# A change to a kernel

A Trainium2 kernel in Tile. Each change is traced through the code before it is run; then its result is given, and at the end why.

## The inputs

From the reference program:

~~~python
D_MODEL = 1024
BATCH = 1
SEQ = 256
DEPTH = 1
MEM_LEN = 256
EPS = 1e-6
NEG_INF = -1e30
BIG = 1e30
GLA_HEADS = 4
GLA_DK = 64
GLA_DV = 128
GLA_RANK = 16
GLA_TAU = 16.0
GLA_CHUNK = 64
NSA_HEADS = 8
NSA_KV_GROUPS = 2
NSA_HPG = NSA_HEADS // NSA_KV_GROUPS
NSA_DH = 64
CMP_BLOCK = 32
CMP_STRIDE = 16
CMP_HIDDEN = 128
SLC_BLOCK = 64
SLC_TOPK = 16
WINDOW = 512
Q_BLOCK = 128
REL_BUCKETS = 32
REL_MAX_DIST = 2048
XA_HEADS = 4
XA_DH = D_MODEL // XA_HEADS
PEER_HEADS = 8
PEER_NKEYS = 128
PEER_EXPERTS = PEER_NKEYS * PEER_NKEYS
PEER_TOPK = 16
PEER_DKEY = 128
PEER_TOKEN_CHUNK = 128
IN_SIZES = (GLA_HEADS * GLA_DK, GLA_HEADS * GLA_DK, GLA_HEADS * GLA_DV, GLA_HEADS * GLA_DV, GLA_RANK,
            NSA_HEADS * NSA_DH,
            NSA_KV_GROUPS * NSA_DH, NSA_KV_GROUPS * NSA_DH,
            NSA_KV_GROUPS * NSA_DH, NSA_KV_GROUPS * NSA_DH,
            NSA_KV_GROUPS * NSA_DH, NSA_KV_GROUPS * NSA_DH,
            NSA_HEADS * 3)
IN_COLS = sum(IN_SIZES)
~~~

The reference program's inputs, by name, type and shape:

~~~text
x: float32 [1, 256, 1024]
mem: float32 [1, 256, 1024]
rel_bias: float32 [32, 8]
norm_mix: float32 [1, 1024]
w_in: float32 [1, 1024, 2856]
gla_gate_w2: float32 [1, 16, 256]
gla_gate_b: float32 [1, 256]
gla_out_norm: float32 [1, 128]
cmp_pos_k: float32 [1, 32, 64]
cmp_pos_v: float32 [1, 32, 64]
cmp_k_w1: float32 [1, 2048, 128]
cmp_k_w2: float32 [1, 128, 64]
cmp_v_w1: float32 [1, 2048, 128]
cmp_v_w2: float32 [1, 128, 64]
w_out: float32 [1, 1024, 1024]
norm_xattn: float32 [1, 1024]
norm_mem: float32 [1, 1024]
xa_wq: float32 [1, 1024, 1024]
xa_wk: float32 [1, 1024, 1024]
xa_wv: float32 [1, 1024, 1024]
xa_wo: float32 [1, 1024, 1024]
norm_ffn: float32 [1, 1024]
peer_wq: float32 [1, 1024, 1024]
peer_subkeys: float32 [1, 8, 2, 128, 64]
peer_down: float32 [1, 16384, 1024]
peer_up: float32 [1, 16384, 1024]
norm_final: float32 [1024]
~~~

## The kernel

This version passes the check below. Parts that the changes do not touch are left out, as marked.

~~~python
from contextlib import ExitStack, nullcontext
import numpy as np
import concourse.bass as bass
import concourse.tile as tile
from concourse import mybir
from concourse._compat import with_exitstack
FT = mybir.dt.float32
FR = mybir.dt.float32r
BF = mybir.dt.bfloat16
I32 = mybir.dt.int32
U32 = mybir.dt.uint32
AF = mybir.ActivationFunctionType
OP = mybir.AluOpType
AX = mybir.AxisListType
T, D, M = 256, 1024, 256
EPS = 1e-6
NEG = -1e30
NLV = 7
NJ = 128
HALF = NJ // 2
LO_AT, KEY_AT = 20, 33
SIZES = (256, 256, 512, 512, 16, 512, 128, 128, 128, 128, 128, 128, 24)
OFF = [0]
for _n in SIZES:
    OFF.append(OFF[-1] + _n)
GQ, GK, GV, GR, GLR, NQ, KC, VC, KS, VS, KW, VW, NG = OFF[:13]
NTOK = 296
BUCKET = list(range(16)) + [16, 22, 30, 40, 54, 73, 99, 134, 182, 246, 332, 450, 609, 825, 1117, 1513]
def bucket_of(n):
    return sum(1 for s in BUCKET[1:] if n >= s)
def constants():
# ... lines 32 to 35 left out
    for l in range(NLV):
# ... lines 37 to 44 left out
        second = [c for c in range(128) if c % par >= h]
        for i, c in enumerate(second):
            m0 = c // par * par + h
            mask[m0 - h:m0, l, i] = 1.0
# ... lines 49 to 55 left out
    for d in range(-255, 256):
        if d >= 0:
            u[bucket_of(d), 255 - d] = 1.0
        else:
            u[32, 255 - d] = NEG
    return eye, np.ascontiguousarray(cst, np.float32), u, lev
C_J, C_MASK = 0, 128
C_ANY = C_MASK + NLV * 64
C_BLK = C_ANY + 2
C_N = C_BLK + 8
@with_exitstack
def body(ctx: ExitStack, tc, a, out, dbg=None):
    nc = tc.nc
    V, S, P, TE = nc.vector, nc.scalar, nc.gpsimd, nc.tensor
    dbg = dbg or {}
    def pool(c, name, bufs=1, **k):
        return c.enter_context(tc.tile_pool(name=name, bufs=bufs, **k))
    keep = pool(ctx, "keep")
    edge = pool(ctx, "edge", side="right")
    edge.tile([128, 8], FT, name="margin")
    stream = pool(ctx, "stream", side="right")
    tmp = pool(ctx, "tmp")
    dram = pool(ctx, "dram", space=bass.MemoryType.DRAM)
    psum = pool(ctx, "psum", space=bass.MemoryType.PSUM)
    def bank(p, tag, bufs):
        return p.tile([128, 512], FT, name=tag, tag=tag, bufs=bufs)
# ... lines 82 to 85 left out
    def show(name, ap):
        if name in dbg:
            nc.sync.dma_start(dbg[name], ap)
    EXPLN = "natural_log_exp_and_others"
    S.preload_act_table_set(EXPLN)
    ident = keep.tile([128, 128], FT, name="ident")
    xh = keep.tile([128, 8, T], FR, name="xh")
    xl = keep.tile([128, 8, T], FR, name="xl")
# ... lines 94 to 97 left out
    def t16(shape, name, dt=FT):
        return fp.tile(shape, dt, name=name, tag="t16")
    def s2(shape, name, dt=FT):
        return fp.tile(shape, dt, name=name, tag="s2", bufs=6)
    xs = t16([128, 2, 2, D], "xs")
    x0, sc = xs[:, 0], xs[:, 1]
    grow = fp.tile([1, D + 128], FT, name="grow", tag="oh")
    for t in range(2):
        for f in range(2):
            nc.sync.dma_start(x0[:, t, f * 512:(f + 1) * 512], xv[:, t, f * 512:(f + 1) * 512])
            if t == 0 and f:
                nc.sync.dma_start(grow[:, :D], a["gammas"][0:1])
    nc.sync.dma_start(ident, a["ident"])
    def split(src, hi, lo, eng=None, hold=()):
        last["hi"] = S.activation(hi, src, AF.Copy)
        with behind(*hold):
            last["lo"] = (eng or V).tensor_sub(lo, src, hi.bitcast(FT))
    def weights(src, c, n, eng=None, hold=()):
        raw = stream.tile([128, c * n], FT, name="raw", tag="raw", bufs=4)
        nc.sync.dma_start(raw, src)
        hi = stream.tile([128, c * n], FR, name="whi", tag="whi", bufs=3)
        lo = stream.tile([128, c * n], FR, name="wlo", tag="wlo", bufs=3)
        split(raw, hi, lo, eng, hold)
        return hi.rearrange("p (c n) -> p c n", c=c), lo.rearrange("p (c n) -> p c n", c=c)
    last = {}
    def mm3(o, lh, ll, rh, rl, start, stop):
        TE.matmul(o, lh, rh, start=start, stop=False)
        TE.matmul(o, lh, rl, start=False, stop=False)
        last["mm"] = TE.matmul(o, ll, rh, start=False, stop=stop)
    def rstd_of(late, early):
        b, v, r, q = (tmp.tile([128, 1], FT, name=f"r{i}", tag=f"r{i}", bufs=2) for i in range(4))
        V.tensor_scalar(b, early, 1.0 / D, EPS, op0=OP.mult, op1=OP.add)
        S.activation(r, late, AF.Ln, bias=b, scale=1.0 / D)
        V.scalar_tensor_tensor(v, late, 1.0 / D, b, op0=OP.mult, op1=OP.add)
        last["exp"] = S.activation(r, r, AF.Exp, scale=-0.5)
        V.scalar_tensor_tensor(q, r, -0.5, r, op0=OP.mult, op1=OP.mult)
        V.tensor_scalar(q, q, v, 1.5, op0=OP.mult, op1=OP.add)
        last["r"] = V.tensor_mul(r, r, q)
        return r
    def square(src, sc, t, f, ssq):
        w = slice(f * 512, (f + 1) * 512)
        S.activation(sc[:, t, w], src[:, t, w], AF.Square, accum_out=ssq[:, t, f:f + 1])
    def sums():
        return tmp.tile([128, 2, 2], FT, name="ssq", tag="ssq", bufs=2)
    def gamma(i):
        g = stream.tile([128, D], FT, name="raw", tag="raw", bufs=4)
        nc.sync.dma_start(g, a["gammas"][i:i + 1].to_broadcast([128, D]))
        return g
    def behind(*ins):
        c = ExitStack()
        for i in ins:
            c.enter_context(tc.issue_after(i))
        return c
    def norm_t(src, r, y, gam, hi, lo, ps, t, hold=(), hold_split=()):
        ts_ = slice(t * 128, (t + 1) * 128)
        for f in range(2):
            n = slice(f * 512, (f + 1) * 512)
            with behind(*hold):
                g = gam[f] if isinstance(gam, list) else gam[:, n]
                V.scalar_tensor_tensor(y[:, t, n], src[:, t, n], r, g, op0=OP.mult, op1=OP.mult)
            p = ps[f % len(ps)]().rearrange("p (c t) -> p c t", c=4)
            for c in range(4):
                k = 4 * f + c
                TE.transpose(p[:, c], y[:, t, k * 128:(k + 1) * 128], ident)
            for c in range(0, 4, 2):
                k = slice(4 * f + c, 4 * f + c + 2)
                with behind(*hold_split):
                    split(p[:, c:c + 2], hi[:, k, ts_], lo[:, k, ts_])
    def proj_t(src, hi, lo, eng=None):
        wh, wl = weights(src, 8, 128, eng)
        p = pj()[:, :T]
        for c in range(8):
            mm3(p, wh[:, c], wl[:, c], hi[:, c], lo[:, c], c == 0, c == 7)
        return p
    def proj_n(src, hi, lo, n, outs, q, eng=None, hold=()):
        wh, wl = weights(src[q], 2, n, eng, hold)
        for c in range(2):
            k = 2 * q + c
            for t in range(2):
                s = slice(t * 128, (t + 1) * 128)
                mm3(outs[t], hi[:, k, s], lo[:, k, s], wh[:, c], wl[:, c], k == 0, k == 7)
    def residual(src, hi, lo, gam, ps):
        o = [[pj() for _ in range(2)], [po() for _ in range(2)]]
        for q in range(3):
            for f in range(2):
                proj_n(src[f], hi, lo, 512, o[f], q)
        w = [weights(src[f][3], 2, 512) for f in range(2)]
        ssq = sums()
        gam = gamma(gam)
        sc = t16([128, 4, D], "sc")
        for t in range(2):
            for f in range(2):
                for c in range(2):
                    k = 6 + c
                    s = slice(t * 128, (t + 1) * 128)
                    mm3(o[f][t], hi[:, k, s], lo[:, k, s], w[f][0][:, c], w[f][1][:, c], False, k == 7)
                n = slice(f * 512, (f + 1) * 512)
                add = V.tensor_add(h[:, t, n], h[:, t, n], o[f][t])
                square(h, sc, t, f, ssq)
        r, exps = [], []
        for t in range(2):
            r.append(rstd_of(ssq[:, t, 1:2], ssq[:, t, 0:1]))
            exps.append(last["exp"].ins)
        scale = (exps[1], last["r"].ins)
        for t in range(2):
            norm_t(h, r[t], sc, gam, xh, xl, ps, t, () if t else (add.ins,), scale)
        return last["hi"].ins
    ssq = sums()
    one = grow[:, D:]
    V.memset(one, 1.0)
    gam = [pn() for _ in range(2)]
    for f in range(2):
        TE.matmul(gam[f], one, grow[:, f * 512:(f + 1) * 512], start=True, stop=True)
    for t in range(2):
        square(x0, sc, t, 0, ssq)
        V.tensor_tensor_reduce(sc[:, t, 512:], x0[:, t, 512:], x0[:, t, 512:], 1.0, 0.0, OP.mult, OP.add,
                               ssq[:, t, 1:2])
        r = rstd_of(ssq[:, t, 1:2], ssq[:, t, 0:1])
        norm_t(x0, r, sc, gam, xh, xl, [pa, po], t)
    scaled = last["r"].ins
    show("xh", xh.bitcast(FT))
    mh = fp.tile([128, 8, M], FR, name="sh", tag="sh")
    ml = fp.tile([128, 8, M], FR, name="sl", tag="sl")
    kcs = fp.tile([128, 2, 2, T], FT, name="kcs", tag="kh")
    mix = ExitStack()
    mx = pool(mix, "mx")
    gw2 = mx.tile([17, 256], FT, name="gw2")
    nc.sync.dma_start(gw2[:16], a["gla_gate_w2"])
    nc.sync.dma_start(gw2[16:], a["gla_gate_b"])
    onesd = mx.tile([128, 128], FT, name="onesd")
    P.memset(onesd, 1.0 / 128)
    o = [pj()[:, :NTOK] for _ in range(2)]
    for q in range(4):
        proj_n(a["w_tok"], xh, xl, NTOK, o, q, P, () if q else (scaled,))
    tok = mx.tile([128, 2, NTOK], FT, name="tok")
    for t in range(2):
        S.activation(tok[:, t], o[t], AF.Copy)
    cst = mx.tile([128, C_N], FT, name="cst")
    nc.sync.dma_start(cst, a["cst"])
    lev = fp.tile([128, 9, 128], FT, name="lev", tag="ol")
# ... lines 238 to 240 left out
    for i in range(2):
        p = proj_t(a["w_t"][i], xh, xl)
        S.activation(qT[:, i], p, AF.Copy, scale=0.125)
    for i in range(2):
        p = proj_t(a["w_t"][2 + i], xh, xl)
        S.activation(kT[:, i], p, AF.Copy)
    levr = mx.tile([128, 9, 128], FR, name="levr")
    V.tensor_copy(levr, lev)
    p = pa()
    for t in range(2):
        TE.transpose(p[:16, t * 128:(t + 1) * 128], tok[:, t, 280:296], ident)
    glr = mx.tile([17, 256], FT, name="glr")
    V.memset(glr, 1.0)
# ... lines 254 to 258 left out
    e = s2([128, 512], "e")
    V.tensor_scalar(e, p, -1.0, None, op0=OP.mult)
    V.tensor_tensor(e, e, p, op=OP.min)
    S.activation(e, e, AF.Exp)
    S.activation(e, e, AF.Ln, bias=1.0)
    V.scalar_tensor_tensor(e, p, 0.0, e, op0=OP.min, op1=OP.subtract)
# ... lines 265 to 276 left out
    ldram = dram.tile([8, 512], FT, name="ldram")
    nc.sync.dma_start(ldram[:, :511], line[:, :511])
    hank = fp.tile([128, 8, 256], FT, name="kl", tag="kl")
    nc.sync.dma_start(hank, bass.AP(tensor=ldram.tensor, offset=ldram.offset, ap=[[1, 128], [512, 8], [1, 256]]))
    Ad = mx.tile([128, 8, 128], FT, name="Ad")
    A01 = mx.tile([128, 4, 128], FT, name="A01")
    p = [pa().rearrange("p (x t) -> p x t", x=4) for _ in range(2)]
    for d in range(2):
        for t in range(2):
            for r in range(2):
                rows = slice(64 * r, 64 * r + 64)
                s = slice(t * 128, (t + 1) * 128)
                TE.matmul(p[r][:, 2 * d + t], kT[rows, d, s], qT[rows, d, s], start=True, stop=True)
    for r in range(2):
        V.tensor_mul(Ad[:, r::2], p[r], ident[:, None, :].to_broadcast([128, 4, 128]))
    mask = cst[:, C_MASK:C_ANY].rearrange("p (l c) -> p l c", l=NLV).bitcast(U32)
    E = t16([128, 2, 2, 8, 128], "E")
    for d in range(2):
        for t in range(2):
            w = slice(t * 256 + d * 128, t * 256 + d * 128 + 128)
            for i in range(2):
                p = pa()
                for l_, o, n in ((0, 0, 4),) if i == 0 else ((4, 0, 3), (7 + t, 3, 1)):
                    ov = p.rearrange("p (l t) -> p l t", l=4)[:, o:o + n]
                    TE.matmul(ov, lah[:, w], levr[:, l_:l_ + n], start=True, stop=False)
                    TE.matmul(ov, lal[:, w], levr[:, l_:l_ + n], start=False, stop=True)
                S.activation(E[:, d, t, 4 * i:4 * i + 4], p.rearrange("p (l t) -> p l t", l=4), AF.Exp)
    B = fp.tile([128, 2, 2, NLV, 64], FT, name="B", tag="oh")
# ... lines 305 to 307 left out
        qv = qT.rearrange("p d (t b s w) -> p (d t) b s w", t=2, s=2, w=hw)
# ... lines 309 to 332 left out
    mt, sc = ms[:, 0], ms[:, 1]
    nc.sync.dma_start(mt, a["mem"].rearrange("(t p) d -> p t d", p=128))
    ssq = sums()
# ... lines 336 to 342 left out
    bias = fp.tile([128, 8, 256], FT, name="bias", tag="h8")
# ... lines 344 to 347 left out
    hid = [mx.tile([128, 2, 16], FT, name=f"hid{i}") for i in range(2)]
    w2 = [mx.tile([128, 128], FT, name=f"w2{i}") for i in range(2)]
    for i, n in enumerate("kv"):
        R = mx.tile([128, 16, 31], FT, name="R", bufs=2)
        pos = mx.tile([128, 16], FT, name="pos", bufs=2)
# ... lines 353 to 368 left out
        w1 = fp.tile([128, 16, 128], FT, name="w1", tag="vl" if i else "vh")
# ... lines 370 to 376 left out
        cb = mx.tile([128, 1], FT, name="cb", bufs=2)
        V.tensor_copy(cb, p[:, 30:31])
        xx = mx.tile([128, 30], FT, name="xx", bufs=2)
        V.tensor_scalar(xx, p[:, :30], cb, None, op0=OP.add)
        yy = mx.tile([128, 30], FT, name="yy", bufs=2)
        V.tensor_mul(yy, xx, xx)
        V.tensor_scalar(yy, yy, 0.044715, 1.0, op0=OP.mult, op1=OP.add)
        V.tensor_mul(yy, yy, xx)
        S.activation(yy, yy, AF.Exp, scale=-2.0 * 0.7978845608028654)
        V.tensor_scalar(yy, yy, 1e30, 1.0, op0=OP.min, op1=OP.add)
# ... lines 387 to 390 left out
    sk = [mx.tile([128, 16 + T], FT, name="sk0"), mx.tile([128, T], FT, name="sk1")]
    p = pn()[:, :32]
    TE.matmul(p, w2[0], hid[0], start=True, stop=True)
# ... lines 394 to 396 left out
    hr = mx.tile([128, 2, 4, 16], FT, name="hr")
# ... lines 398 to 400 left out
    vblk = mx.tile([128, 8, 64], FT, name="vblk")
    V.tensor_tensor(vblk, p[:, None, :].to_broadcast([128, 8, 64]),
                    cst[:, C_BLK:C_N, None].to_broadcast([128, 8, 64]), op=OP.mult)
    nq = mx.tile([128, 4, T], FT, name="nq")
# ... lines 405 to 410 left out
    gt = mx.tile([128, 2, 8, 3], FT, name="gt")
    gts = tok[:, :, 256:280].rearrange("p t (h b) -> p t h b", b=3)
    S.activation(gt, gts, AF.Exp, scale=-1.0)
    V.tensor_scalar(gt, gt, 1e30, 1.0, op0=OP.min, op1=OP.add)
# ... lines 415 to 417 left out
    on = mx.tile([128, 2, 512], FT, name="on")
    for t in range(2):
        ts_ = slice(t * 128, (t + 1) * 128)
# ... lines 421 to 423 left out
        Z = mx.tile([128, 8, 3], FT, name="Z", bufs=2)
        mx_ = mx.tile([128, 8, 2], FT, name="mx_", bufs=2)
        cb_ = mx.tile([128, 8, 16], FT, name="cb_", bufs=2)
        V.memset(cb_, -NEG)
        pob = [po() for _ in range(2)]
        for m in range(4):
# ... lines 430 to 439 left out
            for g in range(2):
                pe = s2([128, 2, 256], "pe")[:, :, :ns]
                pes.append(pe)
                hd = 4 * g + m
                V.tensor_tensor_reduce(pe[:, 0], pA[g][:, 16:16 + ns], bias[:, hd, 256 - ns:], 1.0, 3e38, OP.add, OP.min,
                                       mx_[:, hd, 0:1])
                V.tensor_tensor(cb_[:, hd, :nv], pA[g][:, :nv], bias[:, hd, o:o + 16 * (nv - 1) + 1:16], op=OP.add)
            for g in range(2):
                hd = 4 * g + m
                V.tensor_tensor_reduce(pes[g][:, 1], pS[g], bias[:, hd, 256 - ns:], 1.0, 3e38, OP.add, OP.min,
                                       mx_[:, hd, 1:2])
            for g in range(2):
                hd, pe = 4 * g + m, pes[g]
                for b in range(2):
                    S.activation(pe[:, b], pe[:, b], AF.Exp, bias=mx_[:, hd, b:b + 1], scale=-1.0,
                                 accum_out=Z[:, hd, 1 + b:2 + b])
            pts = []
            for g in range(2):
                pe = pes[g]
                pT = pn()
                for b in range(2):
                    for k in range(t + 1):
                        i = b * (t + 1) + k
                        TE.transpose(pT[:, i * 128:(i + 1) * 128], pe[:, b, k * 128:(k + 1) * 128], ident)
                pt_ = s2([128, 512], "pt_")
                n = 2 * (t + 1) * 128
                if g:
                    S.activation(pt_[:, :n], pT[:, :n], AF.Copy)
                else:
                    V.tensor_copy(pt_[:, :n], pT[:, :n])
                pts.append(pt_)
            for g in range(2):
                hd = 4 * g + m
# ... lines 473 to 478 left out
        cm = mx.tile([128, 8], FT, name="cm", bufs=2)
        V.tensor_reduce(cm, cb_[:, :, :15], op=OP.min, axis=AX.X)
        V.tensor_tensor(cb_, cb_, cm[:, :, None].to_broadcast([128, 8, 16]), op=OP.subtract)
        S.activation(cb_, cb_, AF.Exp, scale=-1.0)
        V.memset(cb_[:, :, 15:], 0.0)
        V.tensor_reduce(Z[:, :, 0], cb_, op=OP.add, axis=AX.X)
        p = pn()
        TE.transpose(p[:, :128], cb_.rearrange("p h n -> p (h n)"), ident)
        pcT = mx.tile([128, 128], FT, name="pcT", bufs=2)
        V.tensor_copy(pcT, p[:, :128])
# ... lines 489 to 491 left out
        TE.matmul(p, pcT, vblk, start=True, stop=True)
        V.tensor_tensor(ov, p.rearrange("p (h d) -> p h d", h=8), Z[:, :, 0:1].to_broadcast([128, 8, 64]),
                        op=OP.mult)
        V.reciprocal(Z[:, :, 1:], Z[:, :, 1:])
        V.tensor_mul(Z[:, :, 1:], Z[:, :, 1:], gt[:, t, :, 1:])
        for b in range(2):
            o3 = s2([128, 8, 64], "o3")
            V.tensor_tensor(o3, pob[b].rearrange("p (h d) -> p h d", h=8),
                            Z[:, :, 1 + b:2 + b].to_broadcast([128, 8, 64]), op=OP.mult)
            V.tensor_add(ov, ov, o3)
    show("on", on)
    gon = mx.tile([128, 1], FT, name="gon")
    nc.sync.dma_start(gon, a["gla_out_norm"])
    gv = mx.tile([128, 2, 512], FT, name="gv")
    o = [pj() for _ in range(2)]
    for q in range(4):
        proj_n(a["w_gv"], xh, xl, 512, o, q, P, () if q else (compressed,))
    for t in range(2):
        S.activation(gv[:, t], o[t], AF.Copy)
    gr = mx.tile([128, 4, T], FT, name="gr")
    for i in range(4):
        p = proj_t(a["w_t"][4 + i], xh, xl, P)
        eg = mx.tile([128, T], FT, name="eg", bufs=2)
        S.activation(eg, p, AF.Exp, scale=-1.0)
        V.tensor_scalar(eg, eg, 1e30, 1.0, op0=OP.min, op1=OP.add)
        V.reciprocal(eg, eg)
        V.tensor_mul(gr[:, i], p, eg)
    oh = fp.tile([128, 8, T], FR, name="oh", tag="oh")
    ol = fp.tile([128, 8, T], FR, name="ol", tag="ol")
    os_ = t16([128, 4, 4, T], "os_")
    orr, og, oq, osq = (os_[:, i] for i in range(4))
    for hp in range(2):
        p = pa().rearrange("p (h t) -> p h t", h=2)
        for j in range(2):
            hd = 2 * hp + j
            vs_ = slice(hd * 128, (hd + 1) * 128)
            TE.matmul(p[:, j, :128], gv[:, 0, vs_], Ad[:, 4 * hp + j], start=True, stop=True)
            TE.matmul(p[:, j, 128:], gv[:, 0, vs_], A01[:, 2 * hp + j], start=True, stop=False)
            TE.matmul(p[:, j, 128:], gv[:, 1, vs_], Ad[:, 4 * hp + 2 + j], start=False, stop=True)
        w = slice(2 * hp, 2 * hp + 2)
        S.activation(osq[:, w], p, AF.Square)
        V.tensor_copy(og[:, w], p)
    ov = osq.rearrange("p h t -> p (h t)")
    for hp in range(2):
        p = pa()
        w = slice(512 * hp, 512 * hp + 512)
        TE.matmul(p, onesd, ov[:, w], start=True, stop=True)
        V.tensor_scalar(ov[:, w], p, EPS, None, op0=OP.add)
    rv = orr.rearrange("p h t -> p (h t)")
    qv = oq.rearrange("p h t -> p (h t)")
    S.activation(rv, ov, AF.Ln)
    S.activation(rv, rv, AF.Exp, scale=-0.5)
    V.tensor_mul(qv, rv, rv)
    V.scalar_tensor_tensor(qv, qv, -0.5, ov, op0=OP.mult, op1=OP.mult)
    V.scalar_tensor_tensor(rv, qv, 1.5, rv, op0=OP.add, op1=OP.mult)
    gvw = og.rearrange("p h t -> p (h t)")
    V.scalar_tensor_tensor(gvw, gvw, gon, rv, op0=OP.mult, op1=OP.mult)
    V.tensor_mul(gvw, gvw, gr.rearrange("p h t -> p (h t)"))
    split(og, oh[:, :4], ol[:, :4])
    show("og", og)
    kh = fp.tile([128, 8, M], FR, name="kh", tag="kh")
    kl = fp.tile([128, 8, M], FR, name="kl", tag="kl")
    vh = fp.tile([128, 2, D], FR, name="vh", tag="vh")
    vl = fp.tile([128, 2, D], FR, name="vl", tag="vl")
    for i in range(8):
        p = proj_t(a["xa_wk"][i], mh, ml)
        split(p, kh[:, i], kl[:, i])
    def values(f):
        o = [po() for _ in range(2)]
        for q in range(4):
            proj_n(a["xa_wv"][f], mh, ml, 512, o, q)
        for t in range(2):
            s = slice(f * 512, (f + 1) * 512)
            split(o[t], vh[:, t, s], vl[:, t, s])
    values(0)
    for c2 in range(2):
        p = pa().rearrange("p (c t) -> p c t", c=2)
        for c in range(2):
            for t in range(2):
                k = 2 * c2 + c
                TE.transpose(p[:, c, t * 128:(t + 1) * 128], on[:, t, k * 128:(k + 1) * 128], ident)
        split(p, oh[:, 4 + 2 * c2:6 + 2 * c2], ol[:, 4 + 2 * c2:6 + 2 * c2])
    h = fp.tile([128, 2, D], FT, name="h", tag="h8")
# ... lines 575 to 582 left out
    qh = fp.tile([128, 8, M], FR, name="sh", tag="sh")
    ql = fp.tile([128, 8, M], FR, name="sl", tag="sl")
    oh = fp.tile([128, 8, T], FR, name="oh", tag="oh")
    ol = fp.tile([128, 8, T], FR, name="ol", tag="ol")
    probs = {}
    def queries(hd):
        for i in range(2 * hd, 2 * hd + 2):
            p = proj_t(a["xa_wq"][i], xh, xl)
            S.activation(qh[:, i], p, AF.Copy, scale=1.0 / 16)
            V.scalar_tensor_tensor(ql[:, i], p, 1.0 / 16, qh[:, i].bitcast(FT), op0=OP.mult, op1=OP.subtract)
    def scores(hd):
        probs[hd] = []
        for t in range(2):
            ts_ = slice(t * 128, (t + 1) * 128)
            p = pa()[:, :M]
            for c in range(2):
                k = 2 * hd + c
                mm3(p, qh[:, k, ts_], ql[:, k, ts_], kh[:, k], kl[:, k], c == 0, c == 1)
            st = xp.tile([128, 2], FT, name="st", bufs=4)
            V.tensor_reduce(st[:, 0:1], p, op=OP.max, axis=AX.X, negate=True)
            pe = xp.tile([128, M], FT, name="pe", bufs=4)
            S.activation(pe, p, AF.Exp, bias=st[:, 0:1], accum_out=st[:, 1:2])
            V.reciprocal(st[:, 1:2], st[:, 1:2])
            V.tensor_scalar(pe, pe, st[:, 1:2], None, op0=OP.mult)
            probs[hd].append(pe)
    def mix_values(hd):
        PTh = xp.tile([128, 2, T], FR, name="PTh", bufs=2)
        PTl = xp.tile([128, 2, T], FR, name="PTl", bufs=2)
        pT = pn().rearrange("p (m t) -> p m t", m=2)
        for t in range(2):
            for m in range(2):
                TE.transpose(pT[:, m, t * 128:(t + 1) * 128], probs[hd][t][:, m * 128:(m + 1) * 128], ident)
        split(pT, PTh, PTl)
        p = pn().rearrange("p (c t) -> p c t", c=2)
        for c in range(2):
            k = 2 * hd + c
            s = slice(k * 128, (k + 1) * 128)
            for m in range(2):
                mm3(p[:, c], vh[:, m, s], vl[:, m, s], PTh[:, m], PTl[:, m], m == 0, m == 1)
        split(p, oh[:, 2 * hd:2 * hd + 2], ol[:, 2 * hd:2 * hd + 2])
    for hd in range(5):
# ... lines 624 to 630 left out
    after = residual(a["xa_wo"], oh, ol, 3, [pa, pn])
    show("h2", h)
    hsave = dram.tile([128, 2, D], FT, name="hsave")
# ... lines 634 to 641 left out
    def large(p):
        return p.tile([128, HALF, T], FT, name="big", tag="big")
    g_half = [large(big0), None]
    idxi = rt.tile([128, T], BF, name="idxi")
    idxj = rt.tile([128, T], BF, name="idxj")
    gp = rt.tile([128, T // 8, 3, 8], BF, name="gp")
    ii2 = rt.tile([128, 128, 2], BF, name="ii2")
    P.iota(ii2, pattern=[[1, 128], [0, 2]], base=0, channel_multiplier=0, allow_small_or_imprecise_dtypes=True)
    subk = ra.tile([128, 8, 128], FT, name="subk")
    nc.sync.dma_start(subk, a["subk"])
    i16 = ra.tile([128, 16, 16], BF, name="i16")
    P.iota(i16, pattern=[[1, 16], [0, 16]], base=0, channel_multiplier=0, allow_small_or_imprecise_dtypes=True)
    vals = ra.tile([128, 2, 16, 16], FT, name="vals")
    ids = ra.tile([128, 2, 16, 16], U32, name="ids")
    def best(hd, pq):
        sc_ = ra.tile([128, 2, 2, 128], FT, name="sc_", bufs=3)
        ps = [pn()[:, :256].rearrange("p (t k) -> p t k", t=2) for _ in range(2)]
        for t in range(2):
            for q in range(2):
                r = slice(64 * q, 64 * q + 64)
                TE.matmul(ps[q][:, t], pq[r, t * 128:(t + 1) * 128], subk[r, hd], start=True, stop=True)
        for q in range(2):
            S.activation(sc_[:, q], ps[q], AF.Copy)
        for t in range(2):
            for q in range(2):
                x = 2 * hd + q
                s2_ = ra.tile([128, 128], FT, name="s2_", bufs=2)
                V.max(vals[:, t, x, :8], sc_[:, q, t])
                V.max_index(ids[:, t, x, :8], vals[:, t, x, :8], sc_[:, q, t])
                V.match_replace(s2_, vals[:, t, x, :8], sc_[:, q, t], -3e38)
                V.max(vals[:, t, x, 8:], s2_)
                V.max_index(ids[:, t, x, 8:], vals[:, t, x, 8:], s2_)
    prev = None
    for hd in range(9):
        pq = None
        if hd < 8:
            with tc.issue_after(after) if hd in (1, 2) else nullcontext():
                p = proj_t(a["peer_wq"][hd], xh, xl, V if hd == 1 else P)
            pq = ra.tile([128, T], FT, name="pq", bufs=3)
            S.activation(pq, p, AF.Copy)
        if prev is not None:
            best(hd - 1, prev)
        prev = pq
    gf = ra.tile([128, T], FT, name="gf")
    top = ra.tile([128, 2, 8, 16], FT, name="top")
    pos = [ra.tile([128, 8, 16], U32, name=f"pos{t}") for t in range(2)]
    NC = 8 * 16 + 8
    for t in range(2):
        v4 = vals[:, t].rearrange("p (h q) k -> p h q k", q=2)
        cand = ra.tile([128, 8, NC], FT, name="cand", bufs=2)
        V.tensor_tensor(cand[:, :, :128].rearrange("p h (a b) -> p h a b", a=8),
                        v4[:, :, 0, :8, None].to_broadcast([128, 8, 8, 16]),
                        v4[:, :, 1, None, :].to_broadcast([128, 8, 8, 16]), op=OP.add)
        V.tensor_tensor(cand[:, :, 128:], v4[:, :, 0, 8:], v4[:, :, 1, 0:1].to_broadcast([128, 8, 8]), op=OP.add)
        for hd in range(8):
            c = cand[:, hd]
            c2_ = ra.tile([128, NC], FT, name="c2_", bufs=2)
# ... lines 699 to 703 left out
    g16 = ra.tile([128, 2, 8, 16], FT, name="g16")
    V.tensor_tensor(g16, top, top[:, :, :, 0:1].to_broadcast([128, 2, 8, 16]), op=OP.subtract)
    keys = []
    def key_pieces():
        for t in range(2):
            idf = ra.tile([128, 16, 16], BF, name="idf", bufs=2)
            V.tensor_copy(idf, ids[:, t])
            id4 = idf.rearrange("p (h q) k -> p h q k", q=2)
            past = ra.tile([128, 8, 16], U32, name="past", bufs=2)
            V.tensor_scalar(past, pos[t], 128, -128, op0=OP.max, op1=OP.add)
            for q in range(2):
                rep = ra.tile([128, 8, 256], BF, name="rep", bufs=2)
                rep4 = rep.rearrange("p h (a k) -> p h a k", a=16)
                S.activation(rep4, id4[:, :, q, :, None].to_broadcast([128, 8, 16, 16]), AF.Copy)
                ab = ra.tile([128, 8, 16], U32, name="ab", bufs=2)
                if q == 0:
                    V.tensor_scalar(ab, pos[t], 4, None, op0=OP.logical_shift_right)
                else:
                    V.tensor_scalar(ab, pos[t], 15, None, op0=OP.bitwise_and)
                abf = ra.tile([128, 8, 16], BF, name="abf", bufs=2)
                V.tensor_tensor(abf, ab, past, op=OP.subtract if q else OP.add)
                yield
                eq = ra.tile([128, 8, 256], BF, name="eq", bufs=2)
# ... lines 727 to 729 left out
                yield
                V.tensor_tensor(eq, eq, rep, op=OP.mult)
                yield
                for w in (128, 64, 32, 16):
                    o = eq[:, :, :w]
                    V.tensor_tensor(o, o, eq[:, :, w:2 * w], op=OP.add)
                r_ = ra.tile([128, 128], FT, name="r_", bufs=4)
                V.tensor_copy(r_.rearrange("p (h k) -> p h k", h=8), eq[:, :, :16])
                keys.append(r_)
                yield
    def gates_exp(ins):
        with tc.issue_after(ins):
            S.activation(g16, g16, AF.Exp)
        gz = ra.tile([128, 16], FT, name="gz")
        gv = g16.rearrange("p t h k -> p (t h) k")
        V.tensor_reduce(gz, gv, op=OP.add, axis=AX.X)
        V.reciprocal(gz, gz)
        V.tensor_tensor(gv, gv, gz[:, :, None].to_broadcast([128, 16, 16]), op=OP.mult)
    def gates_t(ins):
        p, pg = pn(), pn()
        with tc.issue_after(ins):
            for t in range(2):
                TE.transpose(p[:, t * 128:(t + 1) * 128], keys[2 * t], ident)
                TE.transpose(p[:, 256 + t * 128:256 + (t + 1) * 128], keys[2 * t + 1], ident)
                TE.transpose(pg[:, t * 128:(t + 1) * 128], g16[:, t].rearrange("p h k -> p (h k)"), ident)
        V.tensor_copy(idxi, p[:, :T])
        V.tensor_copy(idxj, p[:, T:])
        V.tensor_copy(gf, pg[:, :T])
        rr = ra.tile([128, T], FT, name="rr")
# ... lines 759 to 765 left out
    def one_hots(hf, t0):
        ts_ = slice(t0, t0 + 8)
        def two(x, n):
            return x[:, ts_].rearrange("p (g t) -> p g t", t=2)[:, :, None, :].to_broadcast([128, 4, n, 2])
        OI = rt.tile([128, 4, 128, 2], BF, name="OI", bufs=2)
        V.tensor_tensor(OI, ii2[:, None].to_broadcast([128, 4, 128, 2]), two(idxi, 128), op=OP.is_equal)
        OJ = rt.tile([128, 4, 64, 2], BF, name="OJ", bufs=2)
        V.tensor_tensor(OJ, ii2[:, None, hf * 64:hf * 64 + 64].to_broadcast([128, 4, 64, 2]),
                        two(idxj, 64), op=OP.is_equal)
        J = rt.tile([128, 3, 4, 64, 2], BF, name="J", bufs=2)
        parts = gp[:, t0 // 8].rearrange("p k (g t) -> p (k g) t", t=2)
        made_J = V.tensor_tensor(J.rearrange("p k g j t -> p (k g) j t"),
                                 OJ.rearrange("p g j t -> p (g j t)")[:, None].to_broadcast([128, 3, 512]),
                                 parts[:, :, None, :].to_broadcast([128, 12, 64, 2]), op=OP.mult)
        last["J"] = made_J
        return OI, J
    def gate_map(hf, W, t0):
        hot = [one_hots(hf, t) for t in (t0, t0 + 8)]
        for t, (OI, J) in zip((t0, t0 + 8), hot):
            p = pn().rearrange("p (t j) -> p t j", t=8)
            with tc.issue_after(last["J"].ins):
                for i in range(8):
                    g, q = divmod(i, 2)
                    for k in range(3):
                        TE.matmul(p[:, i], OI[:, g, :, q], J[:, k, g, :, q], start=k == 0, stop=k == 2)
            S.activation(W[:, :, t:t + 8].rearrange("p j t -> p t j"), p, AF.Copy)
    y = [[bank(ysum, "y", 4) for _ in range(2)] for _ in range(2)]
    big1 = None
    pieces, done = key_pieces(), 0
    for hf in range(2):
        gl = g_half[hf]
        W = None
        made = 0
        for jj in range(HALF):
            j = hf * HALF + jj
            if hf == 0 and jj == KEY_AT - 2:
                gates_exp(gelu.ins)
            if hf == 0 and jj == KEY_AT:
                gates_t(last["mm"].ins)
            p = proj_t(a["down_t"][j], xh, xl, P if hf == 0 and jj < LO_AT else V)
            gelu = S.activation(gl[:, jj], p, AF.Gelu_apprx_tanh)
            if hf == 0 and LO_AT <= jj < KEY_AT:
                with tc.issue_after(last["lo"].ins):
                    while done < 16 and done * (KEY_AT - 1 - LO_AT) < 16 * (jj + 1 - LO_AT):
                        next(pieces)
                        done += 1
            first = KEY_AT if hf == 0 else 8
            if jj < first:
                continue
            if W is None:
# ... lines 816 to 818 left out
                W = large(big0 if hf else big1)
            while made < T // 16 and made * (HALF - 2 - first) < (T // 16) * (jj + 1 - first):
                with tc.issue_after(last["lo"].ins) if hf and made < 1 else nullcontext():
                    gate_map(hf, W, made * 16)
                made += 1
        for jj in range(0, HALF, 2):
            g, v = gl[:, jj:jj + 2], W[:, jj:jj + 2]
            with tc.issue_after(last["lo"].ins):
                V.tensor_mul(g, g, v)
            w = [weights(a["up"][:, hf * HALF + jj + i], 1, D, V) for i in range(2)]
            G = [rt.tile([128, 2, T], FR, name=n, bufs=2) for n in ("Gh", "Gl")]
            split(g, *G)
            order = [(i, t, f) for i in range(2) for t in range(2) for f in range(2)]
            if hf and jj == HALF - 2:
                order = [(i, t, f) for t in range(2) for f in range(2) for i in range(2)]
            for i, t, f in order:
                j = hf * HALF + jj + i
                s = slice(t * 128, (t + 1) * 128)
                n = slice(f * 512, (f + 1) * 512)
                mm3(y[t][f], G[0][:, i, s], G[1][:, i, s], w[i][0][:, 0, n], w[i][1][:, 0, n], j == 0, j == NJ - 1)
        if hf == 0:
            g_half[1] = large(big1)
    with tc.issue_after(gelu.ins):
        S.preload_act_table_set(EXPLN)
    gfin = stream.tile([128, D], FT, name="raw", tag="raw", bufs=4)
    nc.sync.dma_start(gfin, a["norm_final"].to_broadcast([128, D]))
    hb = [stream.tile([128, D], FT, name="raw", tag="raw", bufs=4) for _ in range(2)]
    for t in range(2):
        nc.sync.dma_start(hb[t], hsave[:, t])
    ssq, r = sums(), []
    hg = [stream.tile([128, D], FT, name="wlo", tag="wlo", bufs=3) for _ in range(2)]
    for t in range(2):
        sq = stream.tile([128, D], FT, name="whi", tag="whi", bufs=3)
        for f in range(2):
            w = slice(f * 512, (f + 1) * 512)
            V.tensor_add(hb[t][:, w], hb[t][:, w], y[t][f])
            S.activation(sq[:, w], hb[t][:, w], AF.Square, accum_out=ssq[:, t, f:f + 1])
            V.tensor_mul(hg[t][:, w], hb[t][:, w], gfin[:, w])
        r.append(rstd_of(ssq[:, t, 1:2], ssq[:, t, 0:1]))
    for t in range(2):
        for f in range(2):
            w = slice(f * 512, (f + 1) * 512)
            if t and not f:
                S.activation(hg[t][:, w], hg[t][:, w], AF.Copy, scale=r[t])
            else:
                V.tensor_scalar(hg[t][:, w], hg[t][:, w], r[t], None, op0=OP.mult)
            nc.sync.dma_start(out[t * 128:(t + 1) * 128, w], hg[t][:, w])
def arrange(x, mem, rel_bias, norm_mix, w_in, gla_gate_w2, gla_gate_b, gla_out_norm,
            cmp_pos_k, cmp_pos_v, cmp_k_w1, cmp_k_w2, cmp_v_w1, cmp_v_w2, w_out,
            norm_xattn, norm_mem, xa_wq, xa_wk, xa_wv, xa_wo,
            norm_ffn, peer_wq, peer_subkeys, peer_down, peer_up, norm_final):
    A = lambda v: np.ascontiguousarray(np.asarray(v))
    eye, cst, u, lev = constants()
    def by_t(w):
        n = w.shape[1] // 128
        return A(w.reshape(8, 128, n, 128).transpose(2, 1, 0, 3)).reshape(n, 128, 1024)
    def by_n(w, n):
        f = w.shape[1] // n
        return A(w.reshape(4, 2, 128, f, n).transpose(3, 0, 2, 1, 4)).reshape(f, 4, 128, 2 * n)
    w = A(w_in)[0]
    q = w[:, NQ:NQ + 512].reshape(D, 2, 4, 64).transpose(0, 2, 1, 3).reshape(D, 512)
# ... lines 880 to 882 left out
    sk = A(peer_subkeys)[0]
    return {
        "x": A(x)[0], "mem": A(mem)[0], "rel_bias": A(rel_bias),
        "ident": eye, "cst": cst, "u": u, "lev": lev,
        "gammas": A(np.stack([A(g).reshape(D) for g in (norm_mix, norm_xattn, norm_mem, norm_ffn)])),
        "w_t": by_t(w_t), "w_tok": by_n(w_tok, NTOK)[0], "w_gv": by_n(w[:, GV:GV + 512], 512)[0],
# ... lines 889 to 893 left out
        "w_out": by_n(A(w_out)[0], 512), "xa_wq": by_t(A(xa_wq)[0]), "xa_wk": by_t(A(xa_wk)[0]),
        "xa_wv": by_n(A(xa_wv)[0], 512), "xa_wo": by_n(A(xa_wo)[0], 512), "peer_wq": by_t(A(peer_wq)[0]),
        "subk": A(sk.transpose(1, 3, 0, 2)).reshape(128, 8, 128),
        "down_t": A(A(peer_down)[0].reshape(128, 128, 8, 128).transpose(1, 3, 2, 0)).reshape(128, 128, 1024),
        "up": A(peer_up)[0].reshape(128, 128, 1024), "norm_final": A(norm_final).reshape(1, D),
    }
DBG = {}
def kernel(**inputs):
# ... lines 902 to 905 left out
    arrays = arrange(**inputs)
    nc = _bacc.Bacc("TRN2", target_bir_lowering=False, num_devices=1)
    args = {n: nc.dram_tensor(n, v.shape, _mybir.dt.from_np(v.dtype), kind="ExternalInput").ap()
            for n, v in arrays.items()}
    out = nc.dram_tensor("out_0_dram", (T, D), _mybir.dt.float32, kind="ExternalOutput").ap()
    dbg = {n: nc.dram_tensor(n, s, _mybir.dt.float32, kind="ExternalOutput").ap() for n, s in DBG.items()}
    with _tile.TileContext(nc) as tc:
        body(tc, args, out, dbg)
    r = _run(nc, [arrays], core_ids=[0])
    return r.results[0]["out_0_dram"].reshape(1, T, D)
~~~

## The check

Each version is built for the chip and then run in the instruction-level simulator with its race detector on. The run must end, and the outputs must be finite and agree with the reference within bounds. A version can fail by a data race, a semaphore race, a deadlock, NaN or inf, wrong values, a read of memory that it has not written, or a refusal by the build. The simulator fills memory that was never written with NaN and refuses most reads of bytes that still belong to an earlier tile. Tile gives a tile its slot at its first write; tiles of one tag take their slots in the order in which the code first writes them, while other ready work may be reordered; a deadlock over slots is found when the kernel is built.

## Change 1, to the kernel above

~~~diff
--- before.py
+++ after.py
@@ -786,8 +786,10 @@
             with tc.issue_after(last["J"].ins):
                 for i in range(8):
                     g, q = divmod(i, 2)
-                    for k in range(3):
-                        TE.matmul(p[:, i], OI[:, g, :, q], J[:, k, g, :, q], start=k == 0, stop=k == 2)
+                    for k in range(3 if i < 6 else 2):
+                        TE.matmul(p[:, i], OI[:, g, :, q], J[:, k, g, :, q], start=i + k == 0, stop=False)
+                for n, (q, h) in enumerate(((0, 0), (1, 64), (0, 64), (1, 0))):
+                    TE.matmul(p[:, 6 + q], OI[h:h + 64, 3, :, q], J[h:h + 64, 2, 3, :, q], start=False, stop=n == 3)
             S.activation(W[:, :, t:t + 8].rearrange("p j t -> p t j"), p, AF.Copy)
     y = [[bank(ysum, "y", 4) for _ in range(2)] for _ in range(2)]
     big1 = None
~~~

### Trace

1. The diff has one hunk, inside `gate_map`.
 - The k loop becomes `range(3 if i < 6 else 2)`. `start` becomes `i + k == 0` and `stop` becomes False. The target is still `p[:, i]` in one `pn()` bank.
 - Four new matmuls write `p[:, 6 + q]`. They read `OI[h:h + 64, 3, :, q]` and `J[h:h + 64, 2, 3, :, q]`, with (q, h) = (0,0), (1,64), (0,64), (1,0). `stop` is set on the last one.
 - No pool tag, tile or semaphore is added. The names `q` and `h` are local to `gate_map`.

2. Shapes. `p` is `pn().rearrange("p (t j) -> p t j", t=8)`, so each `p[:, i]` is [128, 64] fp32. Eight of them fill 512 columns, which is exactly one 2 KiB bank. `OI` is [128, 4, 128, 2], so `OI[h:h+64, 3, :, q]` is a [64, 128] stationary operand. `J` is [128, 3, 4, 64, 2], so `J[h:h+64, 2, 3, :, q]` is [64, 64] moving. Both are BF in SBUF and both start at partition 0 or at 64, so contraction and start partitions agree. 0 and 64 are legal tile rows. Legality closes.

3. Does any product go missing?
 - i=0: g=0, q=0, k=0,1,2.
 - i=5: g=2, q=1, k=0,1,2.
 - i=6: g=3, q=0, k=0,1.
 - i=7: g=3, q=1, k=0,1.
 
 The k=2 term of i=6 comes from n=0 (rows 0-63) and n=2 (rows 64-127). That of i=7 comes from n=1 (rows 64-127) and n=3 (rows 0-63). Every sum is complete once, apart from fp32 addition order.

4. Does one start serve the whole bank? At i=0, k=0 `start` is True with M=128, so all four quadrants are written. The Trainium skill's PSUM page says such a matmul clears the bits of the whole 2 KiB bank on the quadrants written. At i=1, k=0 the columns 64-127 have clear bits and are overwritten, and k=1,2 add. At i=6, k=0 columns 384-447 are overwritten, and k=1 adds. By n=0 those bits are set, so n=0 and n=2 add. The same holds for i=7 with n=1 and n=3. No later start clears a partial sum. Values close in program order.

5. Does the missing `stop` on the other columns harm the read? The PSUM page says last_mm has no observable effect on hardware, and here n=3, the last writer of the bank, sets `stop`. `S.activation(W[:, :, t:t + 8]..., p, AF.Copy)` reads the tile after all its writers, the last being n=3. That is a cross-engine dependency, which Tile guards with a semaphore. Nothing is found here.

6. Does the local `h` hide the residual buffer? `gate_map` reads `h` only as the loop value, and the outer `h` is untouched. `g` is not used by the new lines, which write 3 literally. Closed.

7. Who orders the four new matmuls among themselves?
 - n=0 uses rows 0-63: row tile 0, columns 384-447.
 - n=1 uses rows 64-127: row tile 64, columns 448-511.
 - n=2 uses row tile 64, columns 384-447.
 - n=3 uses row tile 0, columns 448-511.
 
 All write 128 partitions of the same bank. n=0 and n=1 sit back to back on TensorE and occupy disjoint row groups. The TensorE page of the Trainium skill describes such tiles as running concurrently, with starts about 4 ns apart. Completing in program order does not keep their writes apart in time.

8. Do the disjoint columns of n=0 and n=1 save them? The PSUM page states that different row tiles may not access one bank at the same time, that software must synchronise them, and that the measured error is per bank × quadrant. Both matmuls cover all four quadrants, so columns do not help. The pair n=2, n=3 repeats the case, again with disjoint columns. n=1 and n=2 share row tile 64, so that pair is in series.

9. Is a wait placed between n=0 and n=1? `tc.issue_after(last["J"].ins)` only adds edges from J's producer on issue order, and it places nothing between two matmuls. Two TensorE instructions into one tile get queue order only, which is not enough across row tiles. By contrast, `best` writes `ps[q][:, t]` with `ps` holding one bank per row half, and the Ad scores write `p[r]`, one bank per `r`. The new lines keep no such separation.

10. Reach. `gate_map` runs for both halves, twice per call, so the pair n=0, n=1 is issued on every bank of the map, from the first call on. aside, the order of the scheduler does not matter, because nothing places a wait or drain between the two.

11. Weighing: coverage, written bits, operand legality and names close. What remains is the unordered write of row tiles 0 and 64 into one bank, a PSUM bank conflict met at the first `gate_map`. Wrong values would only follow from that collision. The forecast is a data race.

Verdict before the run: it fails with a data race (chance of passing: 8 in 100).

### Result

The version failed with a data race.

~~~text
PsumBankConflict: PSUM bank conflict (core 0): PE WRITE(pn_4886) and the earlier PE WRITE(pn_4886) both use PSUM bank 1, partitions 0-31, and nothing orders them: the earlier instruction is PE instruction #2752 and engine PE is only synchronized with PE instructions through #2667. PSUM collision: two Tensor Engine matmuls from different row tiles (stationary operands at SBUF partitions 0 and 64, tiling mode 64x128) write the same PSUM bank quadrant (partitions 0-127 and 0-127) without ordering. The PE array runs different row tiles of one tiling mode concurrently; on trn2 this is NRT error 1004 (PSUM_COLLISION) at 4 or more fp32 columns per matmul and silently wrong sums at 1-2 columns.
Prior Instruction I-4909 :  PE Matmult out=[dt.float32@pn_4886_set+384:[[512, 128], [1, 64]]] in=[dt.bfloat16@J_4878_set+1408:[[1536, 64], [2, 64]], dt.bfloat16@OI_4874_set+768:[[1024, 64], [2, 128]]] start_tensor_calc=False stop_tensor_calc=False tile_size=(64, 128) tile_position=(0, 0) ldweights=False 
Current Instruction I-4910 :  PE Matmult out=[dt.float32@pn_4886_set+448:[[512, 128], [1, 64]]] in=[dt.bfloat16@J_4878_set+99713:[[1536, 64], [2, 64]], dt.bfloat16@OI_4874_set+66305:[[1024, 64], [2, 128]]] start_tensor_calc=False stop_tensor_calc=False tile_size=(64, 128) tile_position=(64, 0) ldweights=False 
~~~

## Trying a fix

Steps 7 to 9 found this. I-4909 is n=0 (position (0, 0), offset 384) and I-4910 is n=1 (position (64, 0), offset 448), both in `pn_4886`, bank 1. Each row tile needs its own PSUM tile; the row-64 partials then join `W` by an addition.

~~~diff
--- before.py
+++ after.py
@@ -784,4 +784,5 @@
         for t, (OI, J) in zip((t0, t0 + 8), hot):
             p = pn().rearrange("p (t j) -> p t j", t=8)
+            upper = pn()[:, :128].rearrange("p (t j) -> p t j", t=2)
             with tc.issue_after(last["J"].ins):
                 for i in range(8):
@@ -790,6 +791,9 @@
                         TE.matmul(p[:, i], OI[:, g, :, q], J[:, k, g, :, q], start=i + k == 0, stop=False)
                 for n, (q, h) in enumerate(((0, 0), (1, 64), (0, 64), (1, 0))):
-                    TE.matmul(p[:, 6 + q], OI[h:h + 64, 3, :, q], J[h:h + 64, 2, 3, :, q], start=False, stop=n == 3)
+                    TE.matmul(upper[:, q] if h else p[:, 6 + q], OI[h:h + 64, 3, :, q], J[h:h + 64, 2, 3, :, q],
+                              start=h > 0, stop=h > 0 or n == 3)
             S.activation(W[:, :, t:t + 8].rearrange("p j t -> p t j"), p, AF.Copy)
+            wv = W[:, :, t + 6:t + 8].rearrange("p j t -> p t j")
+            V.tensor_add(wv, wv, upper)
     y = [[bank(ysum, "y", 4) for _ in range(2)] for _ in range(2)]
     big1 = None
~~~

Row tile 64 now writes only `upper` and row tile 0 only `p`, so no bank meets both. Each `upper` column is one complete product, and `tensor_add` reads only one operand from PSUM. The new risk is two `pn` tiles per map; `gates_t` already holds two together, so two slots should exist. The accumulation under one start and missing stops has not yet passed a full run. Both risks look small. Chance of passing: 87 in 100.

The patched version passed the check.

The pass confirms that separate `p` and `upper` banks remove the conflict, that two `pn` tiles fit, and that one start with few stops in `p` gives right values; the patched version was not run on a chip. The patch cures the fault and keeps the row halves. It gives up summing all of columns 384-511 in PSUM, adds a VectorE addition and holds a second `pn` tile per map. `best` already keeps one bank per row half.

## Why change 1 failed

The deciding rule, in the message and on the PSUM page of the Trainium skill, is that different row tiles of one tiling mode may not write one bank × quadrant unordered. Before the change, each matmul of the map contracted all 128 rows from partition 0, so no two row tiles existed and queue order was enough.

A chip would be harmed: each matmul writes 64 fp32 columns, and the PSUM page measured error 1004 at 4 or more columns. Neither version of this kernel was run on a chip.

The trace in hindsight. Steps 7 to 9 decided it.

One clause of step 9 is false: `tc.issue_after` adds edges only to instructions on the engine of the instruction it is given. `last["J"]` is a VectorE instruction and the block holds only TensorE matmuls, so it adds no edge to them. The step's conclusion, that nothing is placed between two matmuls, stands.

The failing run ended at the conflict, so it did not test steps 4 and 5. The patched version keeps the one start of `p` and its missing stops, and it passed, which bears out step 5 and what step 4 says of the writes that stayed in `p`. In the patch n=1 and n=2 overwrite columns of `upper`, so their adds into `p` were not tested. The second pair, n=2 and n=3, has the same shape, but the message does not name it; the patched version separates that pair too.

To carry over. When a matmul is split along its contraction rows, check that halves starting at different SBUF partitions do not write the same PSUM bank and quadrant with nothing that orders them; queue order and disjoint columns do not separate row tiles.
